# A change to a kernel

A Trainium2 kernel in raw Bass for eight cores. Each change is traced through the code before it is run; then its result is given, and at the end why.

## The inputs

From the reference program:

~~~python
D_MODEL = 1024
BATCH = 8
SEQ = 2048
DEPTH = 1
DEC_BATCH = 128
DEC_SEQ = 1
PAST_LEN = 16384
PAGE_SIZE = 128
PLE_DIM = 256
D_FF = 2816
CHUNK = 128
A_GROUPS = 4
A_GROUP_DIM = 128
A_WIDTH = A_GROUPS * A_GROUP_DIM
B_HEADS = 4
B_DK = 128
B_DV = 256
B_KW = B_HEADS * B_DK
B_VW = B_HEADS * B_DV
GATE_RANK = 16
GATE_NORM = 16.0
GLA_BLOCK = 32
EPS = 1e-6
IN_SIZES = (A_WIDTH, A_WIDTH, B_KW, B_KW, B_VW, B_VW, GATE_RANK, D_MODEL, D_MODEL)
IN_COLS = sum(IN_SIZES)
IN_SPLITS = tuple(int(s) for s in np.cumsum(IN_SIZES)[:-1])
kernel_name = "hybrid_gmlp_gla_macaron_step"
def setup_inputs(seed: int = 0) -> dict:
    key = jax.random.key(seed)
    ks = iter(jax.random.split(key, 40))
    def nrm(shape, scale):
        return jax.random.normal(next(ks), shape, jnp.float32) * scale
    def gain(shape):
        return 1.0 + nrm(shape, 0.02)
    L = DEPTH
    return {
        "x_prompt": nrm((BATCH, SEQ, D_MODEL), 1.0),
        "x_sample": nrm((DEC_BATCH, DEC_SEQ, D_MODEL), 1.0),
        "p_prompt": nrm((L, BATCH, SEQ, PLE_DIM), 1.0),
        "p_sample": nrm((L, DEC_BATCH, DEC_SEQ, PLE_DIM), 1.0),
        "state_gla": nrm((L, DEC_BATCH, B_HEADS, B_DK, B_DV), 0.1),
        "g_ffn1": gain((L, D_MODEL)),
        "w_ffn1_in": nrm((L, D_MODEL, 2 * D_FF), D_MODEL ** -0.5),
        "w_ffn1_out": nrm((L, D_FF, D_MODEL), D_FF ** -0.5),
        "g_mix": gain((L, D_MODEL)),
        "w_in": nrm((L, D_MODEL, IN_COLS), D_MODEL ** -0.5),
        "ln_v_g": gain((L, A_WIDTH)),
        "ln_v_b": nrm((L, A_WIDTH), 0.02),
        "w_spatial": nrm((L, A_GROUPS, CHUNK, CHUNK), CHUNK ** -0.5),
        "b_spatial": 1.0 + nrm((L, A_GROUPS, CHUNK), 0.02),
        "w_gate_up": nrm((L, GATE_RANK, B_KW), GATE_RANK ** -0.5),
        "b_gate": nrm((L, B_KW), 0.02),
        "g_gla_out": gain((L, B_DV)),
        "w_proj_a": nrm((L, A_WIDTH, D_MODEL), A_WIDTH ** -0.5),
        "w_proj_b": nrm((L, B_VW, D_MODEL), B_VW ** -0.5),
        "w_out": nrm((L, D_MODEL, D_MODEL), D_MODEL ** -0.5),
        "g_ffn2": gain((L, D_MODEL)),
        "w_ffn2_in": nrm((L, D_MODEL, 2 * D_FF), D_MODEL ** -0.5),
        "w_ffn2_out": nrm((L, D_FF, D_MODEL), D_FF ** -0.5),
        "g_ple": gain((L, D_MODEL)),
        "w_ple_gate": nrm((L, D_MODEL, D_MODEL), D_MODEL ** -0.5),
        "w_ple": nrm((L, PLE_DIM, D_MODEL), PLE_DIM ** -0.5),
        "g_final": gain((D_MODEL,)),
    }
~~~

## The kernel

This version passes the check below. Parts that the changes do not touch are left out, as marked.

~~~python
import math
from contextlib import ExitStack
import numpy as np
import concourse.bass as bass
import concourse.mybir as mybir
from concourse.bass_utils import run_bass_kernel_spmd
F32 = mybir.dt.float32
BF16 = mybir.dt.bfloat16
AF = mybir.ActivationFunctionType
ALU = mybir.AluOpType
EPS = 1e-6
NCORES = 8
D = 1024
KC = 8
DFF = 2816
JH = 22
NS = 16
# ... lines 18 to 20 left out
NT = 2
TCOLS = [912, 1152]
TFIRST = [0, 912]
SEGS = [[(0, 400), (400, 512)], [(0, 384), (384, 384), (768, 384)]]
NBLK = [7, 9]
# ... lines 26 to 28 left out
class Signal:
# ... lines 30 to 32 left out
    def inc(self, *key):
        self.value += self.step
        assert key not in self.values, key
        self.values[key] = self.value
        return self.sem, self.step
    def at(self, *key):
        if self.earlier is None:
            return self.sem, self.step
# ... lines 41 to 60 stand in the diff
    def __init__(self, tiles, loads, earlier):
        self.tiles, self.loads, self.earlier = tiles, loads, earlier
        self.n, self.slot, self.last = 0, {}, {}
        self.order = []
    def take(self, name):
        s = self.n % len(self.tiles)
        before = self.order[self.n - len(self.tiles)] if self.n >= len(self.tiles) else None
        self.n += 1
        self.slot[name] = s
        self.order.append(name)
        return self.tiles[s], self.loads[s], before
    def view(self, name, kc, ncols):
        s = self.earlier["slot"][name] if self.earlier else 0
        return self.tiles[s][:, 0:kc * ncols].rearrange("p (k n) -> p k n", k=kc)
    def loaded(self, name):
        s = self.earlier["slot"][name] if self.earlier else 0
        return self.loads[s].at(name)
    def used(self, name, key):
        self.last[name] = key
    def last_use(self, name):
        return self.earlier["last"][name] if self.earlier else ("none",)
class Ring:
    def __init__(self, tiles, earlier):
        self.tiles, self.earlier = tiles, earlier
        self.n, self.index, self.free = 0, {}, [None] * len(tiles)
    def take(self, key, free):
        i = self.n % len(self.tiles)
        self.n += 1
        before, self.free[i] = self.free[i], free
        self.index[key] = i
        return self.tiles[i], before
    def __call__(self, *key):
        return self.tiles[self.earlier[key] if self.earlier else 0]
def block_at(t, b):
    col = BLK0[t] + 128 * b
    for si, (c0, n) in enumerate(SEGS[t]):
        if c0 <= col < c0 + n:
# ... lines 98 to 103 stand in the diff
def last(t):
    return len(SEGS[t]) - 1
# ... lines 106 to 111 stand in the diff
STEPS_GB = ((0, 1), (1, 1), (0, 5), (1, 5))
STEPS_GA = ((0, 2), (1, 2), (0, 6), (1, 7))
def build(earlier):
    nc = bass.Bass("TRN2", target_bir_lowering=False)
    def din(name, shape):
        return nc.dram_tensor(name, list(shape), F32, kind="ExternalInput").ap()
    def dout(name, shape):
        return nc.dram_tensor(name, list(shape), F32, kind="ExternalOutput").ap()
# ... lines 120 to 123 left out
    w1i_d = din("w_ffn1_in", [D, 2 * DFF])
# ... lines 125 to 146 left out
    with st:
        def sb(name, shape, dt):
            return st.enter_context(nc.sbuf_tensor("s_" + name, list(shape), dt))
        def signal(name, step=1):
            s = Signal(st.enter_context(nc.semaphore(name)), step, earlier["signals"][name] if earlier else None)
            tables.setdefault("signals", {})[name] = s.values
            return s
# ... lines 154 to 167 left out
        x_v = [[zf(x_off[t][si], 8 * n).rearrange("p (k n) -> p k n", k=KC) for si, (c0, n) in enumerate(SEGS[t])] for t in range(NT)]
        xn_v = [[xn_t[:, xn_off[t][si]:xn_off[t][si] + 8 * n].rearrange("p (k n) -> p k n", k=KC) for si, (c0, n) in enumerate(SEGS[t])] for t in range(NT)]
# ... lines 170 to 236 left out
        filled = signal("filled")
# ... lines 238 to 243 left out
        gelu_v = signal("gelu_v")
# ... lines 245 to 274 left out
        yd = signal("yd")
        masks = signal("masks")
# ... lines 277 to 282 stand in the diff
        s0s = [signal(f"s0s{i}", 16) for i in range(4)]
        ys = {(t, si): signal(f"ys{t}{si}", 16) for t in range(NT) for si in range(len(SEGS[t]))}
        cvs = signal("cvs", 16)
        spo = signal("spo", 16)
        bank = Banks(psum)
        slots = Slots(ring, slot_loads, earlier["slots"] if earlier else None)
# ... lines 289 to 298 left out
        yv = yT_d.rearrange("(k p) n -> p k n", p=128)
        def wview(w_d, c0, ncols, kc=KC):
            return w_d.rearrange("(k p) n -> p k n", p=128)[:, 0:kc, c0:c0 + ncols]
        def pe_program(pe):
            late = []
            turn = [0]
            def attach(ins, event):
                if event is not None:
                    ins._wait_ge(*event)
            def stat_feed(norm, t, si, c):
                n = SEGS[t][si][1]
                if c == 0:
                    ps, before = bank.take("st", norm, t, si, free=rinvd.at(norm, t, si), keep=True)
                    if before is not None:
                        pe.wait_ge(*before)
                ins = pe.matmul(bank("st", norm, t, si)[:, 0:n], ones_b[:], sq_of(norm, t, si, c)[:, 0:n], start=(c == 0), stop=(c == KC - 1))
                ins._wait_ge(*squared.at(norm, t, si, c))
                ins.then_inc(*summed.inc(norm, t, si, c))
                if c == KC - 1:
                    bank.drop("st", norm, t, si)
            def stat_later(groups, *key):
                late.append((turn[0] + groups, key))
# ... lines 321 to 324 left out
            def project(key, free, piece, off, rhs, nkc, n, norm=None):
# ... lines 326 to 334 left out
                ins.then_inc(*filled.inc(*key))
                tick()
            def ffn(f, t):
                norm = f"f{f}"
                for G in range(6):
# ... lines 340 to 357 stand in the diff
                    slots.used(pu, ("u", f, t, j, last(t)))
                after = "mix" if f == 1 else "ple"
                for half in range(2):
                    for si, (c0, n) in enumerate(SEGS[t]):
                        if half == 0:
                            pe.wait_ge(*hd.at(f, t, JH - 1, si))
                        for c in range(4 * half, 4 * half + 4):
                            key = ("o", f, t, c, si)
                            ps, before = bank.take(*key, free=xadd.at("f", f, t, c, si))
                            for i, (j0, nj) in enumerate(WO_PIECES):
                                name = ("wo", f, t, half, i)
                                if si == 0 and c == 4 * half:
                                    pe.wait_ge(*slots.loaded(name))
                                view = slots.view(name, nj, 512)
# ... lines 372 to 377 left out
                            ins.then_inc(*filled.inc(*key))
                            stat_later(3 if (c, si) == (KC - 1, last(t)) else 2, after, t, si, c)
                            tick()
            def v_half(t, b, hv):
                name = ("w", t, "v", hv)
                m = NS if b == "s" else 128
                si, off, col = (0, 0, 0) if b == "s" else block_at(t, b)
                if b == 0:
                    pe.wait_ge(*slots.loaded(name))
                view = slots.view(name, KC, 512)
                ps, before = bank.take("vv", t, b, hv, free=(vta if hv else vtd).at(t, b))
                for k in range(KC):
                    ins = pe.matmul(ps[0:m, :], xn_v[t][si][:, k, off:off + m], view[:, k, :], start=(k == 0), stop=(k == KC - 1))
                    if k == 0:
                        attach(ins, before)
                ins.then_inc(*filled.inc("vv", t, b, hv))
                slots.used(name, ("vv", t, b, hv))
                tick()
            def lowrank(t, si):
# ... lines 397 to 400 left out
                for k in range(KC):
                    ins = pe.matmul(ps[0:16, 0:n], wlr[:, k, :], xn_v[t][si][:, k, :], start=(k == 0), stop=(k == KC - 1))
                    ins._wait_ge(*xnd.at("mix", t, si, k))
# ... lines 404 to 413 left out
            def q_or_k(kind, t, si, hh):
                name = ("w", t, kind)
                if (si, hh) == (0, 0):
                    pe.wait_ge(*slots.loaded(name))
                project((kind, t, hh, si), qkd.at(kind, t, hh, si), slots.view(name, KC, 512), hh * 128, xn_v[t][si], KC, SEGS[t][si][1])
                slots.used(name, (kind, t, hh, si))
            def turn_k(t, b):
                si, off, col = (0, 0, 0) if b == "s" else block_at(t, b)
# ... lines 422 to 432 left out
            def scores(t, b):
                si, off, col = block_at(t, b)
# ... lines 435 to 440 left out
            def block_out(t, b):
                gb = GB0[t] + b
                si, off, col = block_at(t, b)
# ... lines 444 to 475 left out
            def epi_sum(t, b):
# ... lines 477 to 481 left out
                for dvc in range(2):
                    ins = pe.matmul(ps[:, 0:4 * w].rearrange("p (h t) -> p h t", h=4), ones_b[:], sq[:, :, dvc, :], start=(dvc == 0), stop=(dvc == 1))
# ... lines 484 to 489 stand in the diff
                step[0] += 1
                if n == 0:
                    ps, before = bank.take("ro", 0, "s", free=yod.at(0, "s"), keep=True)
# ... lines 493 to 517 left out
                if n == NS + 1:
                    epi_sum(0, "s")
                    bank.drop("ro", 0, "s")
# ... lines 521 to 532 stand in the diff
                    v_half(0, "s", 0)
# ... lines 534 to 547 stand in the diff
                    block_out(t, b)
                    block_state(t, b)
# ... lines 550 to 557 left out
                    if phase == 2:
                        q_or_k("k", t, si + 1, 1)
                        q_or_k("q", t, si + 1, 2)
# ... lines 561 to 568 stand in the diff
                    if b + 1 < NBLK[t]:
                        turn_k(t, b + 1)
                        scores(t, b + 1)
# ... lines 572 to 579 stand in the diff
                segs = SEGS[t]
# ... lines 581 to 601 stand in the diff
                    if t == 0 and i in STEPS_VA:
                        sample_step()
                name = ("w", t, "u")
                pe.wait_ge(*slots.loaded(name))
# ... lines 606 to 611 left out
                for half in range(2):
                    name = ("w", t, "gb", half)
                    pe.wait_ge(*slots.loaded(name))
# ... lines 615 to 642 left out
                for half in range(2):
                    pg = ("w", t, "ga", half)
                    pa = ("w", t, "pa")
                    pe.wait_ge(*slots.loaded(pg))
                    for si, (c0, n) in enumerate(segs):
                        for c in range(4 * half, 4 * half + 4):
                            project(("gate", "a", t, c, si), gated.at("a", t, c, si), slots.view(pg, KC, 512), c % 4 * 128, xn_v[t][si], KC, n)
                            if half == 0 and c == 0:
                                if si == 0:
                                    pe.wait_ge(*slots.loaded(pa))
# ... lines 653 to 660 left out
                for half in range(2):
                    pg = ("w", t, "gbb", half)
                    pb = ("w", t, "pb", half)
                    pe.wait_ge(*slots.loaded(pg))
                    order = gate_b_segs(t, half)
                    for si in order:
                        c0, n = segs[si]
                        for c in range(4 * half, 4 * half + 4):
# ... lines 669 to 673 left out
                            if si == order[0] and c == 4 * half:
                                pe.wait_ge(*slots.loaded(pb))
# ... lines 676 to 678 left out
                for si, (c0, n) in enumerate(segs):
                    pe.wait_ge(*mad.at("b", t, KC - 1, si))
                    for c in range(KC):
                        name = ("w", t, "out", c // 4)
                        if si == 0 and c % 4 == 0:
                            pe.wait_ge(*slots.loaded(name))
# ... lines 685 to 687 left out
            def ple(t):
                pe.wait_ge(*pl.at(t))
                for si, (c0, n) in enumerate(SEGS[t]):
                    for c in range(KC):
                        pg, pp = ("w", t, "pg", c // 4), ("w", t, "pl")
                        if si == 0 and c % 4 == 0:
                            pe.wait_ge(*slots.loaded(pg))
                        first = ("ple", t, si) if c == 0 else None
                        project(("gate", "p", t, c, si), gated.at("p", t, c, si), slots.view(pg, KC, 512), c % 4 * 128, xn_v[t][si], KC, n, norm=first)
                        if si == 0 and c == 0:
                            pe.wait_ge(*slots.loaded(pp))
# ... lines 699 to 704 left out
                        project(("proj", "p", t, c, si), pled.at("t", t, c, si), slots.view(pp, 2, 1024), c * 128, pTb[:, :, c0:c0 + n], 2, n)
                        slots.used(pg, ("gate", "p", t, c, si))
                        slots.used(pp, ("proj", "p", t, c, si))
                if t == 0:
# ... lines 709 to 717 stand in the diff
                ffn(2, t)
                ple(t)
            while late:
                stat_feed(*late.pop(0)[1])
        def act_program(act):
# ... lines 723 to 727 left out
            def square(norm, t, si, c):
# ... lines 729 to 733 left out
                if norm == "f1":
                    ins._wait_ge(*xl[t, si, c // 4].at())
# ... lines 736 to 739 left out
                else:
                    ins._wait_ge(*xadd.at("f", 1 if norm == "mix" else 2, t, c, si))
# ... lines 742 to 759 left out
            def ffn(f, t):
                norm = f"f{f}"
                if t > 0 and f == 1:
                    rinv("f1", t, 1)
                    for c in range(KC):
                        square("f1", t, 2, c)
                rinv(norm, t, last(t))
# ... lines 767 to 774 stand in the diff
                            ins.then_inc(*gated.inc("f", f, t, j, si))
                prefetch_ln()
                after = "mix" if f == 1 else "ple"
                for half in range(2):
# ... lines 779 to 783 left out
            def gates(kind, t, order, func, free):
                for c, si in order:
                    n = SEGS[t][si][1]
                    tile = sg_tile((kind, t, c, si), free(c, si))
                    key = ("gb", t, c, si) if kind == "gb" else ("gate", kind, t, c, si)
                    ins = act.activation(tile[:, 0:n], bank(*key)[:, 0:n], func)
                    ins._wait_ge(*filled.at(*key))
                    ins.then_inc(*gated.inc(kind, t, c, si))
            def copy_lr(t, si):
                c0, n = SEGS[t][si]
                if t == 0 and si == 0:
                    act.wait_ge(*init.at("lrT"))
                ins = act.activation(lrT[0:16, c0:c0 + n], bank("lr", t, si)[0:16, 0:n], AF.Copy)
                ins._wait_ge(*filled.at("lr", t, si))
                ins.then_inc(*lr_copied.inc(t, si))
            def decay_log(t, si, hh):
                n = SEGS[t][si][1]
                ps = bank("lg", t, si, hh)
                ins = act.activation(ps[:, 0:n], ps[:, 0:n], AF.Exp, scale=-1.0)
                ins._wait_ge(*filled.at("lg", t, si, hh))
                ins.then_inc(*decay.inc("e", t, si, hh))
                ins = act.activation(ps[:, 0:n], ps[:, 0:n], AF.Ln, bias=1.0)
                ins._wait_ge(*decay.at("e", t, si, hh))
                ins.then_inc(*decay.inc("lp", t, si, hh))
                if t == 0 and si == 0:
                    ins = act.activation(aTs[:, hh * 16:(hh + 1) * 16], ps[:, 0:NS], AF.Exp, scale=-1.0 / 16.0)
                    ins._wait_ge(*decay.at("lp", t, si, hh))
                    ins.then_inc(*decay.inc("a", hh))
            def decay_exp(t, si, hh):
                p0, n = prompt_cols(t, si)
                c0 = SEGS[t][si][0] + p0
                b0 = GB0[t] + seg_blocks(t, si)[0]
                cum = cum_t[hh % 2]
                ins = act.activation(qd[t][:, hh, c0:c0 + n], cum[:, 0:n], AF.Exp, bias=-0.5 * math.log(128.0), scale=-1.0 / 16.0)
                ins._wait_ge(*scand.at(t, si, hh))
                ins.then_inc(*decay.inc("et", t, si, hh))
                ins = act.activation(kd[t][:, hh, c0:c0 + n], cum[:, 0:n], AF.Exp, scale=1.0 / 16.0)
                ins.then_inc(*decay.inc("ei", t, si, hh))
                ins = act.activation(alast[:, hh, b0:b0 + n // 128], cum[:, 127:n:128], AF.Exp, scale=-1.0 / 16.0)
                ins.then_inc(*decay.inc("al", t, si, hh))
            def copy_v(t, b):
                if b == "s":
                    ins = act.activation(vs_s[:, 512:1024], bank("vv", t, b, 1)[0:NS, :], AF.Copy)
                else:
                    if b >= 3:
                        act.wait_ge(*filled.at("sd", t, b - 3))
                    ins = act.activation(vt(t, b)[:, 512:1024], bank("vv", t, b, 1)[:, :], AF.Copy)
                ins._wait_ge(*filled.at("vv", t, b, 1))
                ins.then_inc(*vta.inc(t, b))
# ... lines 833 to 840 left out
            def epi_squares(t, b):
# ... lines 842 to 845 left out
                if t == 1 and b < 2:
                    act.wait_ge(*yd.at(0, 1, KC - 1))
# ... lines 848 to 863 left out
            def state_cast(t, b):
# ... lines 865 to 867 left out
                if gb >= 2:
                    act.wait_ge(*(filled.at("ro", t, b - 1) if b > 0 else filled.at("ro", t - 1, NBLK[t - 1] - 1)))
# ... lines 870 to 875 left out
            def sample_step():
# ... lines 877 to 883 left out
                    ins.then_inc(*sn_cast.inc(n))
# ... lines 885 to 903 stand in the diff
                    epi_squares(t, b)
                    if phase == 0:
                        copy_lr(t, si + 1)
                        decay_log(t, si + 1, 0)
# ... lines 908 to 914 left out
                    if phase == 0:
                        decay_log(t, si + 1, 1)
                        decay_exp(t, si + 1, 0)
                        decay_exp(t, si + 1, 1)
# ... lines 919 to 932 stand in the diff
                    ins = act.activation(gv(t, b)[0:m, :], bank("va", t, b)[0:m, :], AF.Gelu_apprx_tanh)
                    ins._wait_ge(*filled.at("va", t, b))
                    ins.then_inc(*gelu_v.inc(t, b))
# ... lines 936 to 946 left out
                ins._wait_ge(*lnst.at("aggr", t, blocks[-1]))
# ... lines 948 to 970 left out
            def ple(t):
# ... lines 972 to 1002 left out
        def dve_program(dve):
            gain = {"f1": C_GFFN1, "mix": C_GMIX, "f2": C_GFFN2, "ple": C_GPLE}
            def normalise(norm, t, si, ks):
                n = SEGS[t][si][1]
                for k in ks:
                    ins = dve.scalar_tensor_tensor(xn_v[t][si][:, k, :], x_v[t][si][:, k, :], cols[:, gain[norm] + k:gain[norm] + k + 1], rinv_tile(norm, t, si)[:, 0:n], ALU.mult, ALU.mult)
                    if k == 0:
                        ins._wait_ge(*rinvd.at(norm, t, si))
                    ins.then_inc(*xnd.inc(norm, t, si, k))
            def scale_y(t, si, ks):
                n = SEGS[t][si][1]
                x = x_v[t][si]
                for k in ks:
# ... lines 1016 to 1018 left out
                    ins.then_inc(*yd.inc(t, si, k))
            def ffn(f, t):
                norm = f"f{f}"
                if f == 1 and t == 0:
                    normalise(norm, 0, 0, range(KC))
                if f == 1 and t == 1:
# ... lines 1025 to 1032 stand in the diff
                            if (f, t, j) == (2, 0, JH - 1) and si == 0:
                                dve.wait_ge(*cvs.at())
# ... lines 1035 to 1054 left out
            def copy_v(t, b):
                if b == "s":
                    ins = dve.tensor_copy(vs_s[:, 0:512], bank("vv", t, b, 0)[0:NS, :])
                else:
                    if b >= 3:
                        dve.wait_ge(*filled.at("sd", t, b - 3))
                    ins = dve.tensor_copy(vt(t, b)[:, 0:512], bank("vv", t, b, 0)[:, :])
                ins._wait_ge(*filled.at("vv", t, b, 0))
                ins.then_inc(*vtd.inc(t, b))
            def scan(t, si, hh):
                p0, n = prompt_cols(t, si)
                if hh >= 2:
                    dve.wait_ge(*decay.at("al", t, si, hh - 2))
                elif si > 0:
                    dve.wait_ge(*decay.at("al", t, si - 1, hh + 2))
                elif t > 0:
                    dve.wait_ge(*decay.at("al", t - 1, last(t - 1), hh + 2))
                else:
                    dve.wait_ge(*masks.at("WsT"))
                    dve.wait_ge(*init.at("starts1"))
                if t == 0 and si == 0:
                    dve.wait_ge(*decay.at("a", hh))
                ins = dve.tensor_tensor_scan(cum_t[hh % 2][:, 0:n], starts[:, 0:n], bank("lg", t, si, hh)[:, p0:p0 + n], 0.0, ALU.mult, ALU.add)
                ins._wait_ge(*decay.at("lp", t, si, hh))
                ins.then_inc(*scand.inc(t, si, hh))
# ... lines 1080 to 1099 left out
            def mask_scores(t, b):
                gb = GB0[t] + b
                if gb >= 2:
                    dve.wait_ge(*(filled.at("ro", t, b - 2) if b >= 2 else filled.at("ro", t - 1, NBLK[t - 1] + b - 2)))
# ... lines 1104 to 1119 left out
            def epi_norm(t, b):
# ... lines 1121 to 1127 left out
                col = block_at(t, b)[2]
# ... lines 1129 to 1141 left out
            def sample_step():
# ... lines 1143 to 1156 left out
                    ins.then_inc(*s0new.inc(n, hh))
                if n + 1 < NS:
# ... lines 1159 to 1176 stand in the diff
                for b in range(NBLK[t]):
                    si = block_at(t, b)[0]
                    phase = seg_blocks(t, si).index(b) if si < last(t) else None
# ... lines 1180 to 1186 left out
                    if phase == 2:
                        take_k(t, si + 1, 1)
                        take_q(t, si + 1, 2)
# ... lines 1190 to 1197 stand in the diff
                        mask_scores(t, b + 1)
                    if phase == 0:
                        scan(t, si + 1, 1)
                    if b + 1 < NBLK[t]:
                        epi_norm(t, b)
                    if t == 0:
                        sample_step()
# ... lines 1205 to 1211 stand in the diff
                        ins = dve.tensor_scalar(Sf[:, hh, :], Sf[:, hh, :], alast[:, hh, 15:16], None, ALU.mult)
                        if hh == 0:
                            ins._wait_ge(*s_new.at(1, NBLK[1] - 1, 3))
                        ins.then_inc(*s_fin.inc(hh))
                for i, b in enumerate(blocks):
                    m = NS if b == "s" else 128
                    if i > 0:
                        dve.wait_ge(*lnst.at("aggr", t, blocks[i - 1]))
# ... lines 1220 to 1222 left out
                    ins._wait_ge(*gelu_v.at(t, b))
# ... lines 1224 to 1234 left out
                def centre(i, b):
# ... lines 1236 to 1238 left out
                    ins._wait_ge(*lnst.at("aggr", t, blocks[-1]))
                    ins.then_inc(*lnst.inc("ta", t, b))
                def rescale(i, b):
# ... lines 1242 to 1244 left out
                    if b != "s" and i > 0:
                        dve.wait_ge(*vnd.at(t, blocks[i - 1]))
# ... lines 1247 to 1254 left out
                for half in range(2):
                    for si, (c0, n) in enumerate(segs):
                        for c in range(4 * half, 4 * half + 4):
# ... lines 1258 to 1264 left out
                            if half == 0 and c == 0 and si == 0:
                                dve.wait_ge(*yod.at(t, NBLK[t] - 1, 1))
# ... lines 1267 to 1274 left out
                for b in range(NBLK[t]):
                    col = block_at(t, b)[2]
# ... lines 1277 to 1309 left out
                for si, (c0, n) in enumerate(segs):
                    for c in range(KC):
                        x = x_v[t][si][:, c, :]
                        ins = dve.tensor_tensor(x, bank("mo", t, c, si)[:, 0:n], x, ALU.add)
                        ins._wait_ge(*filled.at("mo", t, c, si))
                        ins.then_inc(*xadd.inc("m", t, c, si))
# ... lines 1316 to 1324 stand in the diff
                        ins = dve.tensor_tensor(tile, tile, bank("proj", "p", t, c, si)[:, 0:n], ALU.mult)
                        ins._wait_ge(*filled.at("proj", "p", t, c, si))
                        ins.then_inc(*pled.inc("t", t, c, si))
                        ins = dve.tensor_tensor(x, tile, x, ALU.add)
# ... lines 1329 to 1355 left out
        def pool_program(pool):
            def room(name):
                tile, landed, before = slots.take(name)
                if before is not None:
                    pool.wait_ge(*filled.at(*slots.last_use(before)))
                return tile, landed
            def load(name, src, kc, ncols):
                tile, landed = room(name)
                view = tile[:, 0:kc * ncols].rearrange("p (k n) -> p k n", k=kc)
                pool.dma_start(out=view, in_=src).then_inc(*landed.inc(name))
            def ffn_group(f, t, G):
# ... lines 1367 to 1372 stand in the diff
                tile, landed = room(("fl", f, t))
                view = tile[:].rearrange("p (k n) -> p k n", k=KC)
                pool.dma_start(out=view[:, :, 0:256], in_=wview(w, 2560, 256)).then_inc(*landed.inc("gate half", f, t))
                pool.dma_start(out=view[:, :, 256:512], in_=wview(w, DFF + 2560, 256)).then_inc(*landed.inc(("fl", f, t)))
# ... lines 1377 to 1379 left out
            def constants():
# ... lines 1381 to 1388 left out
                pool.dma_start(out=wlr[:], in_=wview(win_d, 4096, 16)).then_inc(*const["wlr"].inc())
# ... lines 1390 to 1412 left out
            def ple(t):
                if t == 0:
                    pool.wait_ge(*filled.at("ro", 0, "s", NS - 1))
                else:
                    pool.wait_ge(*filled.at("proj", "p", 0, KC - 1, last(0)))
                c0, n = TFIRST[t], TCOLS[t]
                pool.dma_start(out=pTb[:, :, 0:n], in_=pv_[:, :, c0:c0 + n]).then_inc(*pl.inc(t))
                for i in range(2):
                    load(("w", t, "pg", i), wview(wpg_d, i * 512, 512), KC, 512)
# ... lines 1422 to 1428 stand in the diff
                mixer(t)
                for G in range(5):
                    ffn_group(2, t, G)
                ffn_rest(2, t)
                ple(t)
        def sp_program(sp):
            def load_x(t, si):
                c0, n = SEGS[t][si]
                c0 += TFIRST[t]
                for i in range(2):
                    sp.dma_start(out=x_v[t][si][:, 4 * i:4 * i + 4, :], in_=xv[:, 4 * i:4 * i + 4, c0:c0 + n]).then_inc(*xl[t, si, i].inc())
            def store_y(t, si):
                c0, n = SEGS[t][si]
                c0 += TFIRST[t]
                sp.wait_ge(*yd.at(t, si, KC - 1))
                sp.dma_start(out=yv[:, :, c0:c0 + n], in_=x_v[t][si]).then_inc(*ys[t, si].inc())
            def load_s0(n):
                i = n % 4
                if n >= 4:
                    sp.wait_ge(*s0s[i].at(n - 4))
                    sp.wait_ge(*sn_cast.at(n - 4))
# ... lines 1450 to 1455 stand in the diff
                load_s0(n)
            for n in range(NS):
                if n + 3 < NS:
                    load_s0(n + 3)
                sp.wait_ge(*s0new.at(n, 3))
                sp.dma_start(out=ss_d[n].rearrange("h k v -> k h v"), in_=s0b[n % 4]).then_inc(*s0s[n % 4].inc(n))
            sp.wait_ge(*cvd.at())
            sp.dma_start(out=cv_d, in_=cvf).then_inc(*cvs.inc())
            for i in range(4):
                sp.wait_ge(*s0s[i].at(12 + i))
            sp.wait_ge(*sn_cast.at(NS - 1))
            sp.wait_ge(*cvs.at())
            sp.wait_ge(*filled.at("sg", 0, "s"))
            load_x(1, 0)
            sp.wait_ge(*filled.at("o", 2, 0, KC - 1, 1))
            load_x(1, 1)
            load_x(1, 2)
            store_y(0, 0)
# ... lines 1474 to 1485 stand in the diff
                sp.wait_ge(*s0s[i].at(12 + i))
# ... lines 1487 to 1542 left out
def kernel(**inputs):
# ... lines 1544 to 1551 left out
    sp = np.stack([r[i]["sp_out"] for i in range(NCORES)])[None].astype(np.float32)
# ... lines 1553 to 1556 left out
~~~

## The check

Each version is built for the chip and then run in the instruction-level simulator with its race detector on. The run must end, and the outputs must be finite and agree with the reference within bounds. A version can fail by a data race, a semaphore race, a deadlock, NaN or inf, wrong values, a read of memory that it has not written, or a refusal by the build. The simulator fills memory that was never written with NaN and refuses most reads of bytes that still belong to an earlier tile. The race detector takes semaphore waits and drains, with what follows from them, as order. Queue order serves between TensorE's matmuls and transposes, except in the row-tile case below; on another engine it does not order a compute instruction's write after an earlier compute instruction's read, whatever the distance. It also counts as data races, when nothing orders them, two engines on one PSUM bank and 32-partition quadrant, reads included; two matmuls from different row tiles of one tiling mode into one bank and quadrant; and two Pool instructions in which different Q7 cores both read or both write the same 16 partitions, the cores being counted from each operand's start partition. A wait on an engine's compute instruction covers its earlier compute instructions. Most reads of SBUF or PSUM bytes last written under another tensor's name are refused, padding included.

## Change 1, to the kernel above

~~~diff
--- before.py
+++ after.py
@@ -41,20 +41,17 @@
         return self.sem, self.earlier[key]
 class Banks:
     def __init__(self, tiles):
-        self.tiles, self.turn, self.kept = tiles, 0, set()
+        self.tiles, self.queue = tiles, list(range(len(tiles)))
         self.bank, self.free = {}, [None] * len(tiles)
     def take(self, *key, free, keep=False):
-        while self.turn % 8 in self.kept:
-            self.turn += 1
-        i = self.turn % 8
-        self.turn += 1
-        if keep:
-            self.kept.add(i)
+        i = self.queue.pop(0)
+        if not keep:
+            self.queue.append(i)
         before, self.free[i] = self.free[i], free
         self.bank[key] = i
         return self.tiles[i], before
     def drop(self, *key):
-        self.kept.discard(self.bank[key])
+        self.queue.append(self.bank[key])
     def __call__(self, *key):
         return self.tiles[self.bank[key]]
 class Slots:
@@ -98,6 +95,8 @@
             return si, col - c0, col
 def seg_blocks(t, si):
     return [b for b in range(NBLK[t]) if block_at(t, b)[0] == si]
+def ln_blocks(t):
+    return (["s"] if t == 0 else []) + list(range(NBLK[t]))
 def prompt_cols(t, si):
     p0 = NS if (t, si) == (0, 0) else 0
     return p0, SEGS[t][si][1] - p0
@@ -106,6 +105,11 @@
 def gate_b_segs(t, half):
     order = list(range(len(SEGS[t])))
     return order[::-1] if (t, half) == (0, 0) else order
+def ffn_order(f, t, G):
+    segs, rows = range(len(SEGS[t])), range(min(4, JH - 4 * G))
+    if (f, t, G) == (1, 0, 0):
+        return [(si, jj) for half in (0, 2) for si in segs for jj in (half, half + 1)]
+    return [(si, jj) for si in segs for jj in rows]
 WO_PIECES = [(0, 8), (8, 8), (16, 6)]
 STEPS_VA = (3,)
 STEPS_U = ((0, 0), (1, 0))
@@ -277,6 +281,7 @@
         slot_loads = [signal(f"slot{i}", 16) for i in range(NSLOT)]
         xl = {(t, si, i): signal(f"xl{t}{si}{i}", 16) for t in range(NT) for si in range(len(SEGS[t])) for i in range(2)}
         pl = signal("pl", 16)
+        head = [signal("head0", 16), signal("head1", 16)]
         ccols = signal("ccols", 16)
         const = {n: signal("c_" + n, 16) for n in ("lng", "lnb", "wsf", "bcol", "w00", "brow", "wgu", "bg", "wlr")}
         s0l = [signal(f"s0l{i}", 16) for i in range(4)]
@@ -340,18 +345,25 @@
                     if G < 5:
                         pg, pu, nj = ("fg", f, t, G), ("fu", f, t, G), 4
                         vg, vu = slots.view(pg, KC, 512), slots.view(pu, KC, 512)
-                        pe.wait_ge(*slots.loaded(pg))
+                        if (f, t, G) != (1, 0, 0):
+                            pe.wait_ge(*slots.loaded(pg))
                     else:
                         pg, pu, nj = ("fl", f, t), ("fl", f, t), 2
                         vg = slots.view(pg, KC, 512)[:, :, 0:256]
                         vu = slots.view(pg, KC, 512)[:, :, 256:512]
                         pe.wait_ge(*slots.loaded(pg))
-                    for si, (c0, n) in enumerate(SEGS[t]):
-                        for jj in range(nj):
+                    for si, jj in ffn_order(f, t, G):
+                            n = SEGS[t][si][1]
                             j = 4 * G + jj
                             first = (norm, t, si) if G == 0 and jj == 0 else None
+                            if (f, t, G, si, jj) == (1, 0, 0, 0, 0):
+                                pe.wait_ge(*head[0].at())
+                                pe.wait_ge(*head[1].at())
+                            if (f, t, G, si, jj) == (1, 0, 0, 0, 2):
+                                pe.wait_ge(*slots.loaded(pg))
+                                pe.wait_ge(*slots.loaded(pu))
                             project(("g", f, t, j, si), gated.at("f", f, t, j, si), vg, jj * 128, xn_v[t][si], KC, n, norm=first)
-                            if G < 5 and si == 0 and jj == 0:
+                            if G < 5 and si == 0 and jj == 0 and (f, t, G) != (1, 0, 0):
                                 pe.wait_ge(*slots.loaded(pu))
                             project(("u", f, t, j, si), hd.at(f, t, j, si), vu, jj * 128, xn_v[t][si], KC, n)
                     slots.used(pg, ("u", f, t, j, last(t)))
@@ -484,6 +496,21 @@
                     if dvc == 0:
                         ins._wait_ge(*osq.at(t, b, 1))
                 ins.then_inc(*filled.inc("rs", t, b))
+            def va_block(t, i):
+                b = ln_blocks(t)[i]
+                name = ("w", t, "va")
+                view = slots.view(name, KC, 512)
+                if i == 0:
+                    pe.wait_ge(*slots.loaded(name))
+                si, off, col = (0, 0, 0) if b == "s" else block_at(t, b)
+                m = NS if b == "s" else 128
+                ps, before = bank.take("va", t, b, free=gelu_v.at(t, b))
+                for k in range(KC):
+                    ins = pe.matmul(ps[0:m, :], xn_v[t][si][:, k, off:off + m], view[:, k, :], start=(k == 0), stop=(k == KC - 1))
+                    if k == 0:
+                        attach(ins, before)
+                ins.then_inc(*filled.inc("va", t, b))
+                slots.used(name, ("va", t, b))
             step = [0]
             def sample_step():
                 n = step[0]
@@ -521,12 +548,12 @@
             def recurrence(t):
                 lowrank(t, 0)
                 v_half(t, 0, 0)
-                v_half(t, 0, 1)
                 if t == 0:
                     pe.wait_ge(*const["wgu"].at())
                     pe.wait_ge(*const["bg"].at())
                 for hh in range(4):
                     logits(t, 0, hh)
+                v_half(t, 0, 1)
                 v_half(t, 1, 0)
                 v_half(t, 1, 1)
                 if t == 0:
@@ -534,14 +561,15 @@
                     v_half(0, "s", 1)
                 for hh in range(4):
                     q_or_k("q", t, 0, hh)
-                for hh in range(4):
                     q_or_k("k", t, 0, hh)
+                v_half(t, 2, 0)
                 if t == 0:
                     pe.wait_ge(*masks.at("ident"))
                 turn_k(t, 0)
                 scores(t, 0)
                 if t == 0:
                     turn_k(0, "s")
+                v_half(t, 2, 1)
                 for b in range(NBLK[t]):
                     si = block_at(t, b)[0]
                     phase = seg_blocks(t, si).index(b) if si < last(t) else None
@@ -561,8 +589,10 @@
                         q_or_k("k", t, si + 1, 2)
                         q_or_k("q", t, si + 1, 3)
                         q_or_k("k", t, si + 1, 3)
-                    if b + 2 < NBLK[t]:
-                        v_half(t, b + 2, 0)
+                    if b + 3 < NBLK[t]:
+                        v_half(t, b + 3, 0)
+                    elif b + 1 < NBLK[t]:
+                        va_block(t, b + 3 - NBLK[t])
                     if phase == 0:
                         logits(t, si + 1, 0)
                         logits(t, si + 1, 1)
@@ -572,8 +602,8 @@
                         epi_sum(t, b)
                         bank.drop("ro", t, b, 0)
                         bank.drop("ro", t, b, 1)
-                    if b + 2 < NBLK[t]:
-                        v_half(t, b + 2, 1)
+                    if b + 3 < NBLK[t]:
+                        v_half(t, b + 3, 1)
                     if t == 0:
                         sample_step()
             def mixer(t):
@@ -581,21 +611,11 @@
                 if t == 0:
                     pe.wait_ge(*const["wlr"].at())
                 recurrence(t)
-                name = ("w", t, "va")
-                blocks = (["s"] if t == 0 else []) + list(range(NBLK[t]))
-                view = slots.view(name, KC, 512)
-                pe.wait_ge(*slots.loaded(name))
-                for i, b in enumerate(blocks):
-                    si, off, col = (0, 0, 0) if b == "s" else block_at(t, b)
-                    m = NS if b == "s" else 128
-                    ps, before = bank.take("va", t, b, free=gelu_v.at(t, b))
-                    for k in range(KC):
-                        ins = pe.matmul(ps[0:m, :], xn_v[t][si][:, k, off:off + m], view[:, k, :], start=(k == 0), stop=(k == KC - 1))
-                        if k == 0:
-                            attach(ins, before)
-                    ins.then_inc(*filled.inc("va", t, b))
-                    slots.used(name, ("va", t, b))
-                    if i == 0:
+                for i, b in enumerate(ln_blocks(t)):
+                    if i < 2:
+                        continue
+                    va_block(t, i)
+                    if i == 2:
                         epi_sum(t, NBLK[t] - 1)
                         bank.drop("ro", t, NBLK[t] - 1, 0)
                         bank.drop("ro", t, NBLK[t] - 1, 1)
@@ -709,9 +729,10 @@
                     for c in range(KC):
                         stat_later(2 + c // 2, "f1", 1, 2, c)
             pe.wait_ge(*init.at("ones_b"))
-            for si in range(len(SEGS[0])):
-                for c in range(KC):
-                    stat_feed("f1", 0, si, c)
+            for c in range(KC):
+                stat_feed("f1", 0, 0, c)
+            for c in range(KC):
+                stat_later(1 + c // 2, "f1", 0, 1, c)
             for t in range(NT):
                 ffn(1, t)
                 mixer(t)
@@ -767,8 +788,9 @@
                 if t > 0 and f == 1:
                     rinv("fin", t - 1, last(t - 1))
                 for G in range(6):
-                    for si, (c0, n) in enumerate(SEGS[t]):
-                        for j in range(4 * G, min(4 * G + 4, JH)):
+                    for si, jj in ffn_order(f, t, G):
+                            n = SEGS[t][si][1]
+                            j = 4 * G + jj
                             tile = sg_tile(("f", f, t, j, si), hd.at(f, t, j, si))
                             ins = act.activation(tile[:, 0:n], bank("g", f, t, j, si)[:, 0:n], AF.Silu)
                             ins._wait_ge(*filled.at("g", f, t, j, si))
@@ -885,19 +907,24 @@
                 if n == NS + 1:
                     epi_squares(0, "s")
             def recurrence(t):
+                copy_lr(t, 0)
+                decay_log(t, 0, 0)
+                decay_log(t, 0, 1)
+                copy_v(t, 0)
+                decay_exp(t, 0, 0)
+                decay_log(t, 0, 2)
+                decay_exp(t, 0, 1)
+                decay_log(t, 0, 3)
                 rinv("mix", t, last(t))
-                copy_lr(t, 0)
-                copy_v(t, 0)
-                for hh in range(4):
-                    decay_log(t, 0, hh)
+                decay_exp(t, 0, 2)
                 copy_v(t, 1)
-                for hh in range(4):
-                    decay_exp(t, 0, hh)
+                decay_exp(t, 0, 3)
                 if t == 0:
                     copy_v(0, "s")
                 copy_k(t, 0)
                 if t == 0:
                     copy_k(0, "s")
+                copy_v(t, 2)
                 for b in range(NBLK[t]):
                     si = block_at(t, b)[0]
                     phase = seg_blocks(t, si).index(b) if si < last(t) else None
@@ -919,14 +946,14 @@
                     if phase == 1:
                         decay_exp(t, si + 1, 2)
                         decay_exp(t, si + 1, 3)
-                    if b + 2 < NBLK[t]:
-                        copy_v(t, b + 2)
+                    if b + 3 < NBLK[t]:
+                        copy_v(t, b + 3)
                     if t == 0:
                         sample_step()
             def mixer(t):
                 segs = SEGS[t]
                 recurrence(t)
-                blocks = (["s"] if t == 0 else []) + list(range(NBLK[t]))
+                blocks = ln_blocks(t)
                 epi_rms(t, NBLK[t] - 1)
                 for i, b in enumerate(blocks):
                     m = NS if b == "s" else 128
@@ -1025,8 +1052,9 @@
                     normalise(norm, 1, 1, range(KC))
                 y_left = [(si, k) for si in range(2) for k in range(KC)] if (f, t) == (1, 1) else []
                 for G in range(6):
-                    for si, (c0, n) in enumerate(SEGS[t]):
-                        for j in range(4 * G, min(4 * G + 4, JH)):
+                    for si, jj in ffn_order(f, t, G):
+                            c0, n = SEGS[t][si]
+                            j = 4 * G + jj
                             if (f, t, j) == (1, 1, 9) and si == 0:
                                 dve.wait_ge(*ys[0, 0].at())
                                 dve.wait_ge(*ys[0, 1].at())
@@ -1159,18 +1187,18 @@
                     make_kmask(n + 1)
             def recurrence(t):
                 copy_v(t, 0)
-                normalise("mix", t, last(t), range(KC))
-                for hh in range(2):
-                    scan(t, 0, hh)
+                scan(t, 0, 0)
+                scan(t, 0, 1)
                 copy_v(t, 1)
-                for hh in range(2, 4):
-                    scan(t, 0, hh)
+                scan(t, 0, 2)
+                scan(t, 0, 3)
                 if t == 0:
                     copy_v(0, "s")
                 for hh in range(4):
                     take_q(t, 0, hh)
-                for hh in range(4):
                     take_k(t, 0, hh)
+                    normalise("mix", t, last(t), range(2 * hh, 2 * hh + 2))
+                copy_v(t, 2)
                 if t == 0:
                     dve.wait_ge(*masks.at("maskT"))
                 mask_scores(t, 0)
@@ -1190,8 +1218,8 @@
                         take_k(t, si + 1, 2)
                         take_q(t, si + 1, 3)
                         take_k(t, si + 1, 3)
-                    if b + 2 < NBLK[t]:
-                        copy_v(t, b + 2)
+                    if b + 3 < NBLK[t]:
+                        copy_v(t, b + 3)
                     if phase == 0:
                         scan(t, si + 1, 0)
                     if b + 1 < NBLK[t]:
@@ -1205,7 +1233,7 @@
                 epi_norm(t, NBLK[t] - 1)
             def mixer(t):
                 segs = SEGS[t]
-                blocks = (["s"] if t == 0 else []) + list(range(NBLK[t]))
+                blocks = ln_blocks(t)
                 recurrence(t)
                 if t == 1:
                     for hh in range(4):
@@ -1316,9 +1344,10 @@
                         if si > 0 and 3 <= c < 7:
                             normalise("f2", t, si - 1, range(2 * c - 6, 2 * c - 4))
             def ple(t):
-                normalise("ple", t, last(t), range(KC))
                 for si, (c0, n) in enumerate(SEGS[t]):
                     for c in range(KC):
+                        if si == 0 and 1 <= c <= 4:
+                            normalise("ple", t, last(t), range(2 * c - 2, 2 * c))
                         tile = sg_of("p", t, c, si)[:, 0:n]
                         x = x_v[t][si][:, c, :]
                         dve.wait_ge(*gated.at("p", t, c, si))
@@ -1367,6 +1396,18 @@
                 w = w1i_d if f == 1 else w2i_d
                 load(("fg", f, t, G), wview(w, G * 512, 512), KC, 512)
                 load(("fu", f, t, G), wview(w, DFF + G * 512, 512), KC, 512)
+            def first_group():
+                pieces = [(("fg", 1, 0, 0), 0), (("fu", 1, 0, 0), DFF)]
+                views = []
+                for i, (name, c0) in enumerate(pieces):
+                    tile, landed = room(name)
+                    views.append((tile[:].rearrange("p (k n) -> p k n", k=KC), landed))
+                    pool.dma_start(out=views[i][0][:, :, 0:256], in_=wview(w1i_d, c0, 256)).then_inc(*head[i].inc())
+                pool.wait_ge(*head[1].at())
+                for i, (name, c0) in enumerate(pieces):
+                    view, landed = views[i]
+                    pool.dma_start(out=view[:, :, 256:512], in_=wview(w1i_d, c0 + 256, 256)).then_inc(*landed.inc(name))
+                pool.wait_ge(*xl[0, 1, 1].at())
             def ffn_rest(f, t):
                 w = w1i_d if f == 1 else w2i_d
                 wo = (w1o_d if f == 1 else w2o_d).rearrange("(j p) n -> p j n", p=128)
@@ -1422,7 +1463,10 @@
                 load(("w", t, "pl"), wview(wple_d, 0, 1024, kc=2), 2, 1024)
             for t in range(NT):
                 for G in range(5):
-                    ffn_group(1, t, G)
+                    if t == 0 and G == 0:
+                        first_group()
+                    else:
+                        ffn_group(1, t, G)
                     if t == 0 and G == 2:
                         constants()
                 ffn_rest(1, t)
@@ -1450,6 +1494,7 @@
                 sp.dma_start(out=s0b[i], in_=st_d[n].rearrange("h k v -> k h v")).then_inc(*s0l[i].inc(n))
             load_x(0, 0)
             sp.dma_start(out=cols[:], in_=cols_d).then_inc(*ccols.inc())
+            sp.wait_ge(*head[1].at())
             load_x(0, 1)
             sp.wait_ge(*filled.at("g", 1, 0, 12, 0))
             for n in range(3):
@@ -1474,12 +1519,18 @@
             store_y(0, 1)
             sp.wait_ge(*s_fin.at(3))
             sp.dma_start(out=sp_d.rearrange("h k v -> k h v"), in_=Sf[:]).then_inc(*spo.inc())
-            for si in range(3):
+            for si in range(2):
                 store_y(1, si)
+            c0, n = SEGS[1][2]
+            c0 += TFIRST[1]
+            for i in range(4):
+                sp.wait_ge(*yd.at(1, 2, 2 * i + 1))
+                sp.dma_start(out=yv[:, 2 * i:2 * i + 2, c0:c0 + n], in_=x_v[1][2][:, 2 * i:2 * i + 2, :]).then_inc(*ys[1, 2].inc(i))
             for si in range(2):
                 sp.wait_ge(*ys[0, si].at())
-            for si in range(3):
+            for si in range(2):
                 sp.wait_ge(*ys[1, si].at())
+            sp.wait_ge(*ys[1, 2].at(3))
             sp.wait_ge(*cvs.at())
             sp.wait_ge(*spo.at())
             for i in range(4):
~~~

### Trace

1. The diff, in order.
- `Banks`: rotation by `turn` becomes a FIFO `queue` of 8 PSUM banks. A kept bank leaves it until `drop`.
- New helpers `ln_blocks` and `ffn_order`; new semaphores `head0` and `head1`, step 16.
- PE `ffn`: group (1,0,0) runs in halves, with head waits. ACT and DVE `ffn` use the same order.
- PE `va_block`: pulled out of `mixer`, with i = 0 and 1 issued inside `recurrence`.
- PE `recurrence`: V runs three blocks ahead, q and k are interleaved, and logits come earlier.
- PE `mixer`: the va loop starts at i = 2, and the last `epi_sum` follows i == 2. The f1 stats of segment 1 become late.
- ACT and DVE `recurrence`: reordered, `copy_v` at b+3. DVE `ple`: `normalise` is spread.
- Pool: `first_group`. SP: a `head[1]` wait before `load_x(0, 1)`, and `y(1,2)` stored in four DMAs on `ys12`.

2. Head loads. Pool issues columns 0:256 of both slots on `head[0]` and `head[1]`, waits for `head[1]`, then issues columns 256:512 on the slot semaphores. Each of these semaphores gets one increment here.
PE visits (0,0),(0,1),(1,0),(1,1),(0,2),(0,3),(1,2),(1,3). Both heads are waited for before (0,0), and `slots.loaded(pg)` and `slots.loaded(pu)` before (0,2). The first four pairs read columns below 256 only. The last j is 3 and the last si is 1, so `slots.used(pg, ("u", f, t, j, last(t)))` still names the last reader.
Can SP and Pool wait in a circle? SP waits on `head[1]`, whose DMA Pool has issued by then, and Pool then waits on `xl[0, 1, 1]`. There is no circle.

3. Late stats. Entries fall due at turns 1,1,2,2,3,3,4,4. The four projections (0,0) and (0,1), gate and up, supply those turns, so the stats can be finished before g(1,0).
ACT runs `rinv(norm, t, last(t))` before its gates. Could a PE take before that need `gated`? Starting from queue 0..7: st0 takes 0, g 1, st1 2, u 3, g 4, u 5. Nothing is reused, so this closes.
The place in ACT's opening where the first `rinv` stands, and the DVE line that normalises the last segment inside `ffn`, are left out. Nothing is concluded from them.

4. V three ahead. `copy_v` for b >= 3 waits on `filled.at("sd", t, b - 3)`. In iteration b, PE issues `block_out(t, b)` and `block_state(t, b)` before `v_half(t, b + 3, 0)`. The sd of block b is therefore issued before the copy of b+3 needs it, and it covers the earlier PE reads of that V tile. For b < 3 at t = 1, the copy waits on a vv matmul that PE issues after every t = 0 read. This closes.

5. The SP tail. Four DMAs increment `ys[1, 2]` to 16, 32, 48 and 64. The one printed wait, `.at(3)`, asks for 64. The Trainium skill's DMA page warns that an intermediate value with several DMAs in flight proves nothing, but 64 is the full total. `yd.at(1, 2, 2 * i + 1)` covers chunks 2i and 2i+1. This closes.

6. DVE `ple`. With si = 0, c = 1..4 normalises chunks 0:2, 2:4, 4:6 and 6:8 of the last segment. PE reaches that segment only after all of si = 0. Eight PE gate/proj pairs of si = 0 do not need it, so DVE is not held. This closes.

7. `va_block` and its bank. The take is
`ps, before = bank.take("va", t, b, free=gelu_v.at(t, b))`
with keep false, so the bank goes to the queue tail at once and its next taker receives `before = gelu_v.at(t, b)`.
For t = 0, NBLK is 7. At b = 4, b+3 < 7 is false and b+1 < 7 is true, so `va_block(0, 0)` runs, which is block "s". At b = 5, `va_block(0, 1)` runs. At b = 6 neither runs.
When does ACT increment `gelu_v(0, "s")`? The only printed place is ACT `mixer`: `recurrence(t)`, then `epi_rms(t, NBLK[t] - 1)`, then the loop with `AF.Gelu_apprx_tanh`. In ACT's `mixer` the diff changes only `blocks = ln_blocks(t)`; the gelu did not move with the matmul. A second increment under the same key would trip `assert key not in self.values`.

8. Does PE need that bank earlier? At the take in iteration b = 4, `ro(0,4,0)` and `ro(0,4,1)` are held, since the drops for b come later in the iteration. If the sample's `ro(0,"s")` is also held, the queue has 5 banks with the va bank last; without it, 6. The va bank is popped at the 5th or 6th following take at the latest, because later drops append behind it.
Following work on PE:
- iteration 4: the rs work of `epi_sum(0, 4)` and `sample_step`;
- iteration 5: `ro(0,5,0)`, `ro(0,5,1)`, block state, `turn_k(6)`, `scores(6)`, `va(0,0)`, rs;
- iteration 6: `ro(0,6,0)`, `ro(0,6,1)`, block state;
- `mixer`: va i = 2, then `epi_sum(0, 6)`.
Even counting only takes fixed by printed code (ro twice, va, ro twice, va) gives 6. Counting rs, state, transpose and scores, the total is above ten, and the pop comes inside iteration 5.

9. Can ACT reach the gelu before that take? `epi_squares(t, b)` stands in ACT's recurrence body and needs the ro results of blocks 5 and 6. `epi_rms(0, 6)` needs the sums of `epi_sum(0, 6)`, which PE issues only after va i = 2. All of that is behind the PE instruction that takes the va bank.
The take's own wait line is left out for the hidden functions. The pattern in `v_half`, `va_block` and `stat_feed` is to wait on `before`, and the protocol gives the bank no other guard.
The circle is therefore: PE waits for `gelu_v(0, "s")`; ACT issues in program order and first needs the rest of PE's recurrence. The Trainium skill's TensorE page says matmuls start and complete in program order, with only weight loads pulled ahead, so PE cannot pass the blocked matmul.

10. Would t = 1 escape? NBLK is 9, and va(0) comes at b = 6 with two ro banks kept, so the queue has 6. Following: rs(6), ro, ro, state, transpose, scores is already six takes. The same circle exists there, but t = 0 meets it first.
In the old code the first va take followed the whole recurrence and only the last `epi_sum` came after it, so `epi_rms` was reachable within eight takes. The new FIFO does not lengthen this distance enough, as it holds at most eight banks.

11. Weighing. Head loads, late stats, V prefetch and the split store close on printed lines. The early va banks do not: they are released by gelus that ACT issues only after the last block's rms, while PE must recycle those banks to produce that block. This is independent of timing. The run should stop in the first mixer, in the last blocks of the recurrence, as a deadlock. What remains uncertain is left-out code, mainly the waits in the hidden bank users.

Verdict before the run: it deadlocks (chance of passing: 7 in 100).

### Result

The version deadlocked.

~~~text
DeadlockException: Deadlock detected!
simulate(): machine quiescent with 10 timeline(s) still parked — deadlock:
  Core 0: PE waits for ACT, ACT waits for DVE, DVE waits for PE.
  Core 0: PE is stuck at I-1718 (EventSemaphore, just before kernel.py:532): gelu_v (Sem107) is 0 and must be >= 1. ACT I-10095 (Activation, kernel.py:960) would add 1, but comes 29 instructions after I-10066, where ACT is stuck; 16 more instructions would add to it.
  Core 0: ACT is stuck at I-10066 (Activation, kernel.py:904): s0new (Sem136) is 16 and must be >= 20. DVE I-11727 (TensorScalarPtr, kernel.py:1182) would add 1, but DVE is stuck at it; 47 more instructions would add to it.
  Core 0: DVE is stuck at I-11727 (TensorScalarPtr, kernel.py:1182): filled (Sem100) is 182 and must be >= 183. PE I-1722 (Matmult, kernel.py:532) would add 1, but comes 4 instructions after I-1718, where PE is stuck; 924 more instructions would add to it.
  Core 0: PL is stuck at I-13244 (EventSemaphore, just before kernel.py:1394): filled (Sem100) is 182 and must be >= 205. PE I-1722 (Matmult, kernel.py:532) would add 1, but comes 4 instructions after I-1718, where PE is stuck; 924 more instructions would add to it.
  Core 0: 
~~~

## Trying a fix

Steps 7 to 9 found this fault. PE at I-1718 needs `gelu_v` 1, the early "va" bank's release; ACT is 29 instructions short, behind `s0new` 20; DVE needs `filled` 183 from I-1722. A repair must hold both early banks out of `queue` until the last `epi_sum`.

~~~diff
--- before.py
+++ after.py
@@ -505,5 +505,5 @@
                 si, off, col = (0, 0, 0) if b == "s" else block_at(t, b)
                 m = NS if b == "s" else 128
-                ps, before = bank.take("va", t, b, free=gelu_v.at(t, b))
+                ps, before = bank.take("va", t, b, free=gelu_v.at(t, b), keep=i < 2)
                 for k in range(KC):
                     ins = pe.matmul(ps[0:m, :], xn_v[t][si][:, k, off:off + m], view[:, k, :], start=(k == 0), stop=(k == KC - 1))
@@ -620,4 +620,6 @@
                         bank.drop("ro", t, NBLK[t] - 1, 0)
                         bank.drop("ro", t, NBLK[t] - 1, 1)
+                        for early in ln_blocks(t)[:2]:
+                            bank.drop("va", t, early)
                     if t == 0 and i in STEPS_VA:
                         sample_step()
~~~

No recurrence take then meets an early gelu; both banks return after the `epi_sum` that ACT's `epi_rms` needs. The new risk is the count: for t = 0, one sample bank, two "ro" and two "va" leave three rotating. Their likely releases come from state updates, score masks and sample updates that DVE issues before the corresponding `epi_norm`, so no new circle appears. A fault later in t = 1 could still show. Chance of passing: 77 in 100.

The patched version passed the check.

The run confirms that the circle is gone; the patched version was not run on a chip. The patch cures the fault and keeps the early va blocks, giving up two rotating banks until the last `epi_sum`. "A repair must hold both early banks" is too strong: moving the two gelus into ACT's `recurrence`, each ahead of its iteration's `sample_step()`, should break the circle too, if `gv` is free there. The forecast's "likely releases" rest on left-out lines, and the printed DVE loop issues `sample_step()` after the same iteration's `epi_norm(t, b)`, not before it.

## Why change 1 failed

A PSUM bank may return to the FIFO `queue` only if its next taker's wait can be met by work that does not depend on what PE issues after that take. The rule comes from the code: bank reuse plus each engine's program order.

Before the change the va loop followed PE's whole `recurrence`, and of that only the last `epi_sum` was still owed, issued right after the first va take. These are ordinary semaphore waits, so a chip would hang too (not run).

The trace in hindsight. Steps 7 to 9 decided it. Step 8's "the pop comes inside iteration 5" is likely false: 18 sample steps, seven of them in this loop from b = 0, make the step number equal b, and `s0new` at 16 points to n = 4, so iteration 4.

Its list for iteration 4 leaves out `turn_k(0, 5)` and `scores(0, 5)`, which the loop issues after `va_block` and before `epi_sum`. Its list for iteration 5 puts the va take after `turn_k` and `scores`, where the code puts it before them, and its lists for iterations 5 and 6 leave out `sample_step`. Its hedge "5th or 6th" resolves to the 5th, since `ro(0,"s")` is taken at step 0 and dropped only at NS + 1.

Step 9 put ACT's block at `epi_squares` and `epi_rms`; the message shows it earlier, in the sample work, with DVE in the circle. The takes within `sample_step` and the wait on `before` rested on left-out lines; the message settles the wait. Step 10's list has the same slip in order: `turn_k(1, 7)` and `scores(1, 7)` come right after the va take, before the rs work of block 6. Its second circle, at t = 1, was never reached by the failing run; the patched version keeps both early banks there too.

To carry over. When a matmul moves ahead in PE's order but its PSUM evacuation stays put on ACT, count the bank takes between them with held banks subtracted, and check that ACT can reach the evacuation without anything PE issues after the recycled take.
